# A change to a kernel

A Trainium2 kernel in raw Bass. Each change is traced through the code before it is run; then its result is given, and at the end why.

## The inputs

From the reference program:

~~~python
D_MODEL = 2048
BATCH = 1
SEQ = 256
DEPTH = 2
HEAD_DIM = 128
MIX_WIDTH = 2048
Q_BLOCK = 128
ROPE_THETA = 10000.0
EPS = 1e-6
MASKED = -1e30
FORCED = 1e9
NSA_HEADS = 8
NSA_KV_GROUPS = 2
NSA_CMP_LEN = 32
NSA_CMP_STRIDE = 16
NSA_CMP_HIDDEN = 256
NSA_SEL_LEN = 64
NSA_SEL_TOPN = 16
NSA_WINDOW = 512
DIFF_HEADS = 4
DIFF_QK_DIM = 64
DIFF_V_DIM = 128
DSA_HEADS = 12
DSA_KV_HEADS = 4
IDX_HEADS = 16
IDX_DIM = 64
DSA_TOPK_MAX = 256
MEM_HEADS = 4
MEM_LEN = 256
EVEN_SPLITS = (
    NSA_HEADS * HEAD_DIM,
    6 * NSA_KV_GROUPS * HEAD_DIM,
    NSA_HEADS * 3,
    NSA_HEADS * HEAD_DIM,
    DIFF_HEADS * 2 * DIFF_QK_DIM,
    DIFF_HEADS * 2 * DIFF_QK_DIM,
    DIFF_HEADS * DIFF_V_DIM,
    DIFF_HEADS * DIFF_V_DIM,
    MEM_HEADS * HEAD_DIM,
    MEM_HEADS * HEAD_DIM,
)
EVEN_IN = sum(EVEN_SPLITS)
ODD_IN = sum(ODD_SPLITS)
N_MIXERS = 2
N_ATTN_LAYERS = (DEPTH + N_MIXERS - 1) // N_MIXERS
N_RNN_LAYERS = DEPTH // N_MIXERS
GRID_W = 64
N_KV_HEADS = 4
CONV_W = 4
def setup_inputs(seed=0):
    out = dict(first_inputs(seed))
    for name, value in second_inputs(seed + 1).items():
        if name != "x":
            out[name + "_2"] = value
    return out
def setup_inputs(seed=0):
    import zlib
    import numpy as np
    out = dict(_drawn_inputs(seed))
    spreads = {}
    factors = {'mem_norm_gain': 8.0,
     'mem_qk_gain': 8.0,
     'nsa_qk_gain': 8.0,
     'diff_qk_gain': 4.472,
     'diff_lambda': 5.586,
     'diff_subln_gain': 4.977,
     'dsa_qk_gain': 8.0,
     'norm_mix_2': 3.554,
     'norm_ffn_2': 2.804,
     'attn_q_gain_2': 8.0,
     'attn_k_gain_2': 8.0,
     'rnn_b_a_2': 49.386,
     'rnn_b_i_2': 36.29,
     'rnn_conv_b_2': 3.407}
    for name, (base, spread) in spreads.items():
        noise = np.random.default_rng([zlib.crc32(name.encode()), seed]).standard_normal(out[name].shape)
        drawn = base * np.exp(spread * noise) if base else spread * noise
        out[name] = __import__('jax').numpy.asarray(drawn.astype(out[name].dtype))
    for name, factor in factors.items():
        out[name] = (out[name] * factor).astype(out[name].dtype)
    return out
~~~

## The kernel

This version passes the check below. Parts that the changes do not touch are left out, as marked.

~~~python
import math
from contextlib import ExitStack
import numpy as np
import concourse.bass as bass
import concourse.mybir as mybir
F32 = mybir.dt.float32
F32R = mybir.dt.float32r
BF16 = mybir.dt.bfloat16
ACT = mybir.ActivationFunctionType
ALU = mybir.AluOpType
AX = mybir.AxisListType.X
P = 128
T = 256
# ... lines 14 to 18 left out
DH = 128
NSA_H, NSA_G = 8, 2
NSA_R = NSA_H // NSA_G
DIFF_H, DIFF_D = 4, 64
# ... lines 23 to 26 left out
GQA_H, GQA_G = 16, 4
CMP_LEN, CMP_STRIDE, CMP_HID = 32, 16, 256
NCMP = (T - CMP_LEN) // CMP_STRIDE + 1
D_FF = 5632
FT = D_FF // P
CHUNK = 512
RAW = 4
# ... lines 34 to 38 left out
EVEN = dict(q=0, kc=1024, vc=1280, ks=1536, vs=1792, kw=2048, vw=2304, g=2560, z=2584,
            bq=3608, bk=4120, bv=4632, bz=5144, mq=5656, mz=6168)
# ... lines 41 to 54 left out
LAMBDA_INIT = 0.8 - 0.6 * math.exp(-0.3 * 0)
# ... lines 56 to 79 left out
    for half, tag in ((64, "128"), (32, "64")):
        put("cos" + tag, np.cos(angles(tok, half)))
        put("sin" + tag, np.sin(angles(tok, half)))
    last = np.zeros((64,), np.int64)
# ... lines 84 to 94 left out
class Signal:
    def __init__(self, ctx, nc, name, step=1):
        self.sem = ctx.enter_context(nc.semaphore(name))
        self.base = 0
        self.step = step
    def at(self, n):
        return (self.base + n) * self.step
    def advance(self, n):
        self.base += n
    def mark(self):
        return Mark(self.sem, self.base, self.step)
class Mark:
    def __init__(self, sem, base, step):
        self.sem, self.base, self.step = sem, base, step
    def at(self, n):
        return (self.base + n) * self.step
class Chain:
    def __init__(self, ctx, nc, name):
        self.sem = ctx.enter_context(nc.semaphore(name))
# ... lines 114 to 120 left out
def build(nc, i, out):
    ctx = ExitStack()
    with ctx:
# ... lines 124 to 128 left out
        def take(name, shape, dt=F32, offset=None):
# ... lines 130 to 157 left out
        e.CB, _ = take("causal_bf16", [P, P], BF16)
        e.IB, _ = take("ident_bf16", [P, P], BF16)
        e.NB, nb_off = take("topk_bias_bf16", [P, MT, T], BF16)
        e.LAM, _ = take("lambda", [P, 8])
# ... lines 162 to 184 left out
        e.turned = lambda q: e.PR[:, q % 2, (2048, 3608)[q // 2]:(2048, 3608)[q // 2] + 4 * T]
        e.PS = ctx.enter_context(nc.psum_tensor("psum", [P, 8, 512], F32))
# ... lines 187 to 199 left out
        e.s_hnorm = Signal(ctx, nc, "s_hnorm")
        e.s_roped = Signal(ctx, nc, "s_roped")
        e.s_turned = Signal(ctx, nc, "s_turned")
        e.s_quarterturned = Signal(ctx, nc, "s_quarterturned")
# ... lines 204 to 209 stand in the diff
        e.s_inverse = Signal(ctx, nc, "s_inverse")
        e.s_factor = Signal(ctx, nc, "s_factor")
        e.s_pturned = Signal(ctx, nc, "s_pturned")
        e.s_pcopied = Signal(ctx, nc, "s_pcopied")
        e.s_pv = Signal(ctx, nc, "s_pv")
        e.s_stored = Signal(ctx, nc, "s_stored")
# ... lines 216 to 226 left out
        e.s_first = Signal(ctx, nc, "s_first")
# ... lines 228 to 291 left out
        e.v_chain, e.a_chain, e.p_chain = (Chain(ctx, nc, f"s_{n}_chain") for n in ("vector", "scalar", "pool"))
# ... lines 293 to 297 left out
        flow.add(Gemm, evac="kv", prep=Summed(e, GC_MEM, [e.s_early] + [e.s_memt[b // 2] for b in range(1, 8)], STREAM), beside=Constants(e))
        even = Even(e)
        flow.add(Gemm, evac="proj", prep=Given(e, e.X[:], GC_NORM, e.s_x, [e.s_xt[b // 2] for b in range(8)], GIVEN_LEAD), post=even.heads, beside=even)
        flow.add(Gemm, evac="resid", prep=LateGated(e, even, [(EVEN["q"], EVEN["z"], 1024), (EVEN["bq"], EVEN["bz"], 512),
                                                              (EVEN["mq"], EVEN["mz"], 512)], MIXED_LEAD))
        odd = Odd(e)
        flow.add(Gemm, evac="proj", prep=Norm(e, e.X[:], GC_NORM + KT, lead=CHUNK_LEAD, quarters=(0, 1, 2)), post=odd.heads, beside=odd)
        flow.add(Gemm, evac="resid", prep=LateGated(e, odd, [(ODD["q"], ODD["z"], 1536), (ODD["mq"], ODD["mz"], 512)]))
        gqa = Gqa(e)
        flow.add(Gemm, evac="proj", prep=Norm(e, e.X[:], GC_MIX, lead=CHUNK_LEAD, quarters=(0, 1, 2)), post=gqa.heads, beside=gqa)
        proj = flow.stages[-1]
        flow.add(Gemm, evac="resid", prep=GqaTurn(e, gqa, proj), beside=GqaLate(gqa, proj.granules), order=LATE_QUARTER)
        flow.add(FfnUp, prep=Norm(e, e.X[:], GC_FFN, lead=CHUNK_LEAD, quarters=(0, 1, 2)))
        flow.add(FfnDown)
        rnn = Recurrent(e)
        flow.add(Gemm, evac="xy", prep=Norm(e, e.X[:], GC_MIX + KT, lead=HALF_LEAD), beside=rnn)
        flow.add(Gemm, evac="resid", prep=RnnTurn(e, rnn))
        flow.add(FfnUp, prep=Norm(e, e.X[:], GC_FFN + KT, lead=CHUNK_LEAD, quarters=(0, 1, 2)))
# ... lines 316 to 322 left out
        return dict(first=CHUNK, view=lambda c, q: v[:, q, :, bass.ds(c * CHUNK, CHUNK)])
    def chunked(w, chunks):
        v = w.rearrange("(q k p) n -> p q k n", p=P, k=4)
        return dict(first=chunks[0][1], chunks=chunks, view=lambda c, q: v[:, q, :, chunks[c][0]:chunks[c][0] + chunks[c][1]])
# ... lines 327 to 344 left out
def load(e, sp, g, dst, src, k=None):
    slot = k
# ... lines 347 to 349 left out
    sp.dma_start(dst, src).then_inc(e.s_load[slot].sem, 16)
# ... lines 351 to 357 left out
def arrived(e, eng, slot, rounds):
    eng.wait_ge(e.s_load[slot].sem, e.s_load[slot].at(rounds))
# ... lines 360 to 400 left out
class Stage:
# ... lines 402 to 413 left out
    def split_hi(self, act, j, slot, rounds, n=GRAN):
        e = self.e
        if not self.opening(j):
            act.wait_ge(self.load[slot].sem, self.load[slot].at(rounds))
        for b in range(2):
            if self.opening(j):
                self.prep.turn_hi(act, 0, (b,))
                if b == 0:
                    act.wait_ge(e.s_opening.sem, e.s_opening.at(1))
                    e.nc.scalar.activation(e.WH[0][:, 0:n // 4], e.RAW[0][:, 0:n // 4], ACT.Copy).then_inc(e.s_openhi.sem, 1)
                    act.wait_ge(e.s_opening_next.sem, e.s_opening_next.at(1))
                    e.nc.scalar.activation(e.WH[0][:, n // 4:n // 2], e.RAW[0][:, n // 4:n // 2], ACT.Copy).then_inc(self.hi.sem, 1)
# ... lines 426 to 432 left out
    def split_lo(self, dve, j, slot, n=GRAN, between=None):
# ... lines 434 to 458 left out
class Gemm(Stage):
    def __init__(self, e, prev, evac, prep=None, post=None, beside=None, order=()):
# ... lines 461 to 467 left out
        self.kind, self.post, self.last = evac, post, n - 1
# ... lines 469 to 474 left out
        self.evac = e.s_evac.mark()
# ... lines 476 to 483 left out
        at = 2 * ((self.first_bank + c) % 2)
# ... lines 485 to 489 left out
    def sync(self, sp):
        e = self.e
        for j, (c, q) in enumerate(self.order):
# ... lines 493 to 497 left out
            if self.opening(j):
                dst = e.RAW[0][:].rearrange("p (k n) -> p k n", n=w)
                for k, part in enumerate((e.s_opening, e.s_opening_next)):
                    sp.dma_start(dst[:, k:k + 1], self.view(c, q)[:, k:k + 1]).then_inc(part.sem, 16)
                self.prev.second(sp)
                sp.dma_start(dst[:, 2:4], self.view(c, q)[:, 2:4]).then_inc(e.s_load[0].sem, 16)
            elif not self.fetched(j):
                load(e, sp, self.g0 + j, e.RAW[j % 4][:, 0:4 * w].rearrange("p (k n) -> p k n", n=w), self.view(c, q), j % 4)
    def evacuate(self, eng, c):
# ... lines 507 to 509 left out
        if self.kind in ("proj", "xy", "kv"):
            if self.kind == "kv":
                dst = e.KV[:, c // 2][:, :, c % 2 * CHUNK:c % 2 * CHUNK + w]
            elif self.kind == "xy":
                dst = self.beside.tokens(c)
            else:
                dst = e.PR[:, :, x0:x0 + w]
# ... lines 517 to 584 left out
        for part in (self.prep, self.beside, self.post):
# ... lines 586 to 625 left out
class First(Stage):
# ... lines 627 to 631 left out
    def before_load(self, sp, j):
        e, i = self.e, self.e.i
        if j == 0:
            sp.dma_start(e.turned(0)[:, 0:2 * T], i["mem_turned"][:, 0:2 * T]).then_inc(e.s_early.sem, 16)
        if 0 < j < 4:
            sp.dma_start(e.turned(j), i["mem_turned"][:, 4 * j * T:4 * (j + 1) * T]).then_inc(e.s_memt[j].sem, 16)
        if j == 6:
            sp.dma_start(e.CT[:, P:CT_N], i["consts"][:, P:CT_N]).then_inc(e.s_const.sem, 16)
        if 8 <= j < 12:
# ... lines 641 to 645 left out
            sp.dma_start(e.turned(q), i["x_turned"][:, 4 * q * T:4 * (q + 1) * T]).then_inc(e.s_xt[q].sem, 16)
# ... lines 647 to 650 left out
    def second(self, sp):
        e = self.e
        sp.dma_start(e.turned(0)[:, 2 * T:4 * T], e.i["mem_turned"][:, 2 * T:4 * T]).then_inc(e.s_memt[0].sem, 16)
# ... lines 654 to 668 left out
class Constants:
# ... lines 670 to 685 left out
    def pool(self, pool):
# ... lines 687 to 691 left out
        for at, src in self.row_loads:
            pool.dma_start(e.G[:, at:at + src.shape[1]], src.to_broadcast([P, src.shape[1]])).then_inc(e.s_rows.sem, 16)
# ... lines 694 to 697 left out
    def scalar(self, act, s):
# ... lines 699 to 701 left out
        if s == self.LAMBDA:
            act.wait_ge(e.s_setup.sem, e.s_setup.at(1))
            nc.scalar.activation(e.LAM[:, 2:4], e.LAM[:, 0:2], ACT.Exp).then_inc(e.s_setup.sem, 1)
    def vector(self, dve, s):
        e, nc, ch = self.e, self.e.nc, self.e.v_chain
        if s == self.COPY:
# ... lines 708 to 711 left out
            ch(dve, nc.vector.tensor_copy(e.CB[:], e.CT[:, CT["causal"]:CT["causal"] + P]))
            ch(dve, nc.vector.tensor_copy(e.IB[:], e.CT[:, 0:P]))
            for at, n, f in ((GROW["mem"], DH, DH ** -0.5), (GROW["mem"] + 2 * DH, DH, DH ** -0.5),
                             (GROW["nsa"], DH, DH ** -0.5), (GROW["diff"], DIFF_D, DIFF_D ** -0.5),
                             (GROW["dsa"], DH, DH ** -0.5), (GROW["aq"], DH, DH ** -0.5),
                             (GROW["subln"], DH, 1.0 - LAMBDA_INIT)):
                ch(dve, nc.vector.tensor_scalar(e.G[:, at:at + n], e.G[:, at:at + n], float(f), None, ALU.mult))
            lam = e.G[:, GROW["lam"]:GROW["lam"] + 256].rearrange("p (a b d) -> p a b d", a=2, b=2)
            ch(dve, nc.vector.tensor_tensor(e.STAT[:, 0:128].rearrange("p (a d) -> p a d", a=2), lam[:, :, 0, :], lam[:, :, 1, :], ALU.mult))
            nc.vector.tensor_reduce(e.LAM[:, 0:2], e.STAT[:, 0:128].rearrange("p (a d) -> p a d", a=2), AX, ALU.add).then_inc(e.s_setup.sem, 1)
# ... lines 722 to 729 stand in the diff
        self.out, self.evac = e.s_out.mark(), prev.evac
        e.s_out.advance(4)
    def sync(self, sp):
        e = self.e
        dst = e.out[0].rearrange("(m p) d -> p m d", p=P)
        for part, (m, lo, hi) in enumerate(((slice(0, MT), 0, 2), (slice(0, 1), 2, 4), (slice(1, 2), 2, 3), (slice(1, 2), 3, 4))):
            cols = slice(lo * CHUNK, hi * CHUNK)
            sp.wait_ge(self.evac.sem, self.evac.at(part + 1))
            sp.dma_start(dst[:, m, cols], e.X[:, m, cols]).then_inc(self.out.sem, 16)
# ... lines 739 to 747 left out
        self.banks, self.mid_tensor, self.before = banks, mid_tensor, before
# ... lines 749 to 758 left out
class Turn:
# ... lines 760 to 763 left out
        self.turned, self.ahi, self.alo = e.s_turned.mark(), e.s_ahi.mark(), e.s_alo.mark()
# ... lines 765 to 770 left out
    def turn(self, pe, q):
        e = self.e
        for k in range(4 * q, 4 * q + 4):
            self.ready(pe, k)
            b = k // 2
            before = [x for x in range(b) if self.banks[x] == self.banks[b]]
            if k % 2 == 0 and before and before[-1] // 2 not in self.quarters:
                pe.wait_ge(self.alo.sem, self.alo.at(before[-1] + 1))
# ... lines 779 to 781 left out
            if k % 2:
                last.then_inc(self.turned.sem, 1)
# ... lines 784 to 790 left out
        if self.lead is not None and q in self.lead.mid_tensor:
            self.turn(pe, self.lead.mid_tensor[q])
    def after_tensor(self, pe, q):
        if self.lead is not None and q in self.lead.late_tensor:
# ... lines 795 to 802 left out
        if self.lead is not None and q in self.lead.late_halves:
# ... lines 804 to 811 left out
        if self.lead is not None and q in self.lead.late_halves:
# ... lines 813 to 827 left out
    def source(self, eng, b):
        eng.wait_ge(self.turned.sem, self.turned.at(b + 1 - 2 * len(self.quarters)))
# ... lines 830 to 859 left out
class Norm(Turn):
# ... lines 861 to 868 left out
    def source(self, eng, b):
        q = b // 2
        if q in self.quarters:
            eng.wait_ge(self.qturned.sem, self.qturned.at(self.quarters.index(q) + 1))
# ... lines 873 to 877 left out
    def blocks(self, dve, j):
        e = self.e
        for q, first, count in self.quarters and BLOCK_SLOTS[self.slots].get(j, ()):
            if first == 0:
                dve.wait_ge(*self.final[q])
            for n in range(first, first + count):
                rows, cols = divmod(n, 4)
                src = self.src[32 * rows:32 * rows + 32, :, q * CHUNK:(q + 1) * CHUNK].rearrange("p m (k x c) -> p m k x c", k=4, x=4)[:, :, :, cols, :]
                dst = e.XB[32 * cols:32 * cols + 32, 4 * q:4 * q + 4, :].rearrange("p k (m x t) -> p m k x t", m=MT, x=4)[:, :, :, rows, :]
# ... lines 887 to 909 left out
    def after_lo(self, dve, q):
        super().after_lo(dve, q)
        e = self.e
        if q == 3:
# ... lines 914 to 916 left out
            e.nc.vector.reciprocal(e.RS[:], self.rt).then_inc(self.scaled.sem, 1)
# ... lines 918 to 933 left out
class Summed(Given):
# ... lines 935 to 956 left out
    def sum_lo(self, dve, j):
# ... lines 958 to 962 left out
        if j == self.MEAN:
# ... lines 964 to 966 left out
            e.nc.vector.reciprocal(e.RS[:], self.rt).then_inc(self.scaled.sem, 1)
# ... lines 968 to 984 left out
        self.evac, self.chunks = prev.evac, prev.chunks
# ... lines 986 to 998 left out
def heads(view, at, n, w=DH):
    return view[:, :, at:at + n * w].rearrange("p m (h d) -> p m h d", h=n)
class Heads:
# ... lines 1002 to 1004 left out
        self.evac, self.square, self.hsquare, self.hmean, self.hroot, self.hnorm = (
            s.mark() for s in (e.s_evac, e.s_square, e.s_hsquare, e.s_hmean, e.s_hroot, e.s_hnorm))
        self.chunks = [[] for _ in chunks]
        of = lambda x: [c for c, (x0, w) in enumerate(chunks) if x0 <= x < x0 + w][0]
        for col, count, w, gain, rot in groups:
# ... lines 1010 to 1038 left out
        out, at = [], c0
# ... lines 1040 to 1053 left out
        at = 64 + (job["index"] % 5 * 3 + kind) * 16
        return self.e.STAT[:, at:at + n]
    def scalar(self, act, c, q):
        e = self.e
        jobs = self.of(c)
        if q == 1 and jobs:
            act.wait_ge(self.evac.sem, self.evac.at(c + 1))
            if jobs[0]["index"]:
                act.wait_ge(self.hmean.sem, self.hmean.at(jobs[0]["index"]))
# ... lines 1063 to 1068 left out
        if q == 2:
            for job in jobs:
                act.wait_ge(self.hmean.sem, self.hmean.at(job["index"] + 1))
                e.nc.scalar.activation(self.stat(job, 1), self.stat(job, 0), ACT.Sqrt).then_inc(self.hroot.sem, 1)
    def vector(self, dve, c, q):
        e = self.e
        ch = e.v_chain
        for job in self.of(c):
            h, w = job["v"].shape[2:]
            if q == 1:
                dve.wait_ge(self.hsquare.sem, self.hsquare.at(job["index"] + 1))
# ... lines 1080 to 1082 left out
            if q == 2:
                dve.wait_ge(self.hroot.sem, self.hroot.at(job["index"] + 1))
# ... lines 1085 to 1094 left out
    def pool(self, pool):
        e = self.e
        ch = e.p_chain
        mult = lambda out, a, b: e.nc.gpsimd.tensor_tensor(out, a, b, ALU.mult)
        for n, job in enumerate(self.jobs):
# ... lines 1100 to 1105 left out
            else:
                pool.wait_ge(self.hnorm.sem, self.hnorm.at(job["index"] + 1))
# ... lines 1108 to 1124 left out
            elif job["rot"] is not None:
                if job["gain"] is not None:
                    ch(pool, last)
                cos, sin, pairs = job["rot"]
                half = w // (2 * pairs)
# ... lines 1130 to 1171 left out
def tab(e, name, pairs, a, half, h):
    t = e.CT[:, CT[name]:CT[name] + MT * pairs * half].rearrange("p (m a d) -> p m a d", m=MT, a=pairs)[:, :, a, :]
    return t.unsqueeze(2).to_broadcast([P, MT, h, half])
class Pairs:
    TURN, VALUES, STATS = 1, 2, 304
    def __init__(self, e, turns, pairs, E, PT):
        self.e, self.turns, self.pairs, self.E, self.PT = e, turns, pairs, E, PT
        self.at = {p["slot"]: n for n, p in enumerate(pairs)}
        self.order = sorted(turns)
        self.hturned, self.hcopied, self.score, self.negmax, self.exp, self.clamped, self.inverse, self.factor, self.pturned, self.pcopied, \
# ... lines 1182 to 1192 stand in the diff
    def final(self, slot):
        return self.stored.sem, self.stored.at(1 + max(n for s, n in self.at.items() if s <= slot))
    def turned(self, x):
        k = max(k for k, s in enumerate(self.order) if x in self.turns[s]["cols"])
        return self.hcopied.sem, self.hcopied.at(k + 1)
# ... lines 1198 to 1204 stand in the diff
    def O(self, n):
        return self.e.PS[:, 6, 0:T].rearrange("p (i d) -> p i d", i=2)
# ... lines 1207 to 1217 stand in the diff
    def sync(self, sp, s):
        pass
    def pool(self, pool):
        pass
    def tensor(self, pe, s):
        e, nc = self.e, self.e.nc
        if s in self.turns:
            t, k = self.turns[s], self.order.index(s)
# ... lines 1226 to 1234 left out
        if s in self.at:
            n = self.at[s]
            p = self.pairs[n]
            for ready in p["scores"]:
# ... lines 1239 to 1246 stand in the diff
            last.then_inc(self.score.sem, 1)
        if self.VALUES and s - self.VALUES in self.at:
            n = self.at[s - self.VALUES]
            p = self.pairs[n]
            pe.wait_ge(self.pcopied.sem, self.pcopied.at(n + 1))
            if n:
# ... lines 1253 to 1259 stand in the diff
            last.then_inc(self.pv.sem, 1)
        if s - self.TURN in self.at:
            n = self.at[s - self.TURN]
# ... lines 1263 to 1269 stand in the diff
            last.then_inc(self.pturned.sem, 1)
    def scalar(self, act, s):
        e, nc = self.e, self.e.nc
        if s - 2 in self.at:
            n = self.at[s - 2]
            act.wait_ge(self.negmax.sem, self.negmax.at(n + 1))
            if n:
                act.wait_ge(self.pturned.sem, self.pturned.at(n))
            for i in range(2):
                nc.scalar.activation(self.E[:, i, 0:self.pairs[n]["keys"]], self.S(n)[:, i, :], ACT.Exp, bias=self.col(0, n)[:, i:i + 1],
                                     accum_out=self.col(1, n)[:, i:i + 1]).then_inc(self.exp.sem, 1)
        if s - 2 - self.TURN in self.at:
            n = self.at[s - 2 - self.TURN]
# ... lines 1283 to 1290 left out
    def between(self, dve, s):
        nc = self.e.nc
        if s - 2 in self.at:
            n = self.at[s - 2]
            if self.VALUES and n >= 4:
                dve.wait_ge(self.stored.sem, self.stored.at(n - 3))
            self.maxima(dve, n)
        if self.VALUES and s - 2 - self.VALUES in self.at:
            n = self.at[s - 2 - self.VALUES]
            p = self.pairs[n]
            dve.wait_ge(self.pv.sem, self.pv.at(n + 1))
            if n in self.factors:
                dve.wait_ge(self.factor.sem, self.factor.at(self.factors.index(n) + 1))
                r = self.col(4, n)
# ... lines 1305 to 1314 stand in the diff
                ins = nc.vector.scalar_tensor_tensor(p["dst"], self.O(n)[:, 1, :], r[:, 1:2], p["dst"], ALU.mult, ALU.add)
            else:
                ins = nc.vector.tensor_tensor(p["dst"], self.O(n), r.unsqueeze(2).to_broadcast([P, 2, DH]), ALU.mult)
# ... lines 1318 to 1332 stand in the diff
    QUADS, GROUPS = 4, CMP_LEN // 4
    FOLD, SECOND = (14, 22), (15, 23)
    STATS_AT = 368
    def __init__(self, e):
        c, pr, kv = EVEN, e.PR, e.KV[:, 0]
        self.e, self.heads = e, even_heads(e)
        evac = e.s_evac.mark()
        self.evac = evac
        head = lambda x, m: pr[:, m, x:x + DH]
        keys = lambda view, x: view[:, :, x:x + DH]
        turn = lambda view, x, ready, cols=None: dict(view=view[:, :, x:x + 2 * P], heads=2, ready=ready, cols=range(x, x + 2 * P) if cols is None else cols)
# ... lines 1344 to 1351 left out
        turns = {8: turn(kv, 0, [ready(None)], ()), 9: turn(kv, 256, [ready(None)], (None,)),
                 12: turn(pr, 0, [ready(0)]), 13: turn(pr, 256, [ready(0)]), 16: turn(pr, 512, [ready(512)]), 17: turn(pr, 768, [ready(512)]),
                 20: turn(pr, c["ks"], [ready(c["ks"])]), 23: turn(pr, c["kw"], [ready(c["kw"])]),
                 32: turn(pr, c["bq"], [ready(c["bq"])]), 33: turn(pr, c["bq"] + 256, [ready(c["bq"])]),
                 36: turn(pr, c["bk"], [ready(c["bk"])]), 37: turn(pr, c["bk"] + 256, [ready(c["bk"])]),
                 44: turn(pr, c["mq"], [ready(c["mq"]), (self.added.sem, self.added.at(2))]), 45: turn(pr, c["mq"] + 256, [ready(c["mq"])])}
        self.order, self.turns, self.hcopied = sorted(turns), turns, e.s_hcopied.mark()
        pairs = []
        for h in range(NSA_H):
            g = h // NSA_R * DH
            for m in range(MT):
                pairs.append(dict(slot=self.ATTEND + 2 * h + m, keys=(m + 1) * P, q=[head(h * DH, m)] * 2,
                                  k=[keys(pr, c[x] + g)[:, 0:m + 1, :] for x in ("ks", "kw")], v=[keys(pr, c[x] + g) for x in ("vs", "vw")],
# ... lines 1365 to 1380 stand in the diff
                              mask=None, scores=[self.turned(x), self.turned(None)], values=[], dst=keys(pr, x), sum=None, factor=None))
        buffers = pr[:, :, c["kc"]:c["kc"] + 512].rearrange("p j (i k) -> p j i k", i=2)
        super().__init__(e, turns, pairs, buffers[:, 0], buffers[:, 1])
        late = EVEN_CHUNKS[10][0]
        self.weights = [pr[:, :, x:x + 512] for x in (c["bz"], c["mz"], c["mq"], late + 312)]
        self.BLOCKS = pr[:, :, c["bq"]:c["bq"] + 1024].rearrange("p j (l x) -> p j l x", l=CMP_LEN)
        self.PARTS = pr[:, 0, c["bv"]:c["bv"] + 512].rearrange("p (j n) -> p j n", j=2)
        self.HIDT = pr[:, 1, c["bv"]:c["bv"] + 256].rearrange("p (j i g c) -> p j i g c", j=2, i=2, g=NSA_G)
        self.KC, self.SQ = (pr[0:64, 1, c["bv"] + x:c["bv"] + x + DH] for x in (256, 384))
# ... lines 1390 to 1419 left out
    def tensor(self, pe, s):
# ... lines 1421 to 1448 left out
        if s in self.SECOND:
# ... lines 1450 to 1454 left out
            last.then_inc(self.second.sem, 1)
# ... lines 1456 to 1458 left out
        if s == self.CHOSEN:
            pe.wait_ge(self.compressed.sem, self.compressed.at(1))
            pe.wait_ge(*self.turned(768))
# ... lines 1462 to 1468 left out
        if s == self.PROBS:
            pe.wait_ge(self.cprob.sem, self.cprob.at(1))
            pe.wait_ge(*self.turned(EVEN["kw"]))
# ... lines 1472 to 1475 left out
        if s in self.ADDED:
            (m, g), k = self.ADDED[s], sorted(self.ADDED).index(s)
            if k:
                pe.wait_ge(self.added.sem, self.added.at(k))
            if k >= 2:
                pe.wait_ge(*self.turned(EVEN["mq"] + 256))
            for r in range(NSA_R):
# ... lines 1483 to 1488 stand in the diff
        return self.EC(m).rearrange("p (r g c) -> p r g c", r=NSA_R, g=NSA_G)[:, :, :, 0:NCMP]
    def scalar(self, act, s):
        e, nc = self.e, self.e.nc
        nb = NSA_G * NCMP
        st = e.STAT[0:64, 448:452]
        super().scalar(act, s)
        if s - 1 in self.FOLD:
            j = self.FOLD.index(s - 1)
            act.wait_ge(self.group.sem, self.group.at((j + 1) * self.GROUPS))
            nc.scalar.activation(self.PARTS[:, j, :], e.PS[:, 6 - j, 0:CMP_HID], ACT.Copy).then_inc(self.parts.sem, 1)
        if s - 2 in self.FOLD:
            j = self.FOLD.index(s - 2)
# ... lines 1501 to 1504 left out
        if s == self.SECOND[0] + 2:
            act.wait_ge(self.second.sem, self.second.at(1))
# ... lines 1507 to 1514 left out
        if s == self.PROBS + 2:
            act.wait_ge(self.cturned.sem, self.cturned.at(1))
            for m in range(MT):
                nc.scalar.activation(self.ECT(m), e.PS[0:64, 6 + m, :], ACT.Copy).then_inc(self.ccopied.sem, 1)
        n = MT * DIFF_H
        if s == self.SUBLAYER:
            act.wait_ge(*super().final(self.DIFF + 7))
# ... lines 1522 to 1527 left out
        at = self.STATS_AT + (2 * k + m) * 8
        return self.e.STAT[:, at:at + 8]
    def vector(self, dve, s):
# ... lines 1531 to 1572 left out
        if s == self.SECOND[1] + 2:
            dve.wait_ge(self.second.sem, self.second.at(2))
            nc.vector.tensor_copy(e.VC[:], e.PS[0:64, 4, 128:128 + DH]).then_inc(self.compressed.sem, 1)
        shape = [P, NSA_R, NSA_G, NCMP]
# ... lines 1577 to 1622 left out
class Odd(Pairs):
    UNITS = {9: (0, 3), 10: (1, 3), 12: (0, 0), 13: (1, 0), 17: (0, 1), 18: (1, 1), 19: (0, 2), 20: (1, 2)}
    TWICE, SELECT, ATTEND, MEMORY = 9, 23, 31, 43
    def __init__(self, e):
        c, pr, kv = ODD, e.PR, e.KV[:, 1]
        self.e, self.heads = e, odd_heads(e)
        evac = e.s_evac.mark()
        head = lambda x, m: pr[:, m, x:x + DH]
        keys = lambda view, x: view[:, :, x:x + DH]
# ... lines 1632 to 1634 left out
        self.copied, self.index, self.relu, self.accumulated, self.biased = (
            s.mark() for s in (e.s_twice, e.s_index, e.s_relu, e.s_accumulated, e.s_biased))
# ... lines 1637 to 1646 left out
        values = [(evac.sem, evac.at(8))]
        pairs = []
        for h in range(0, DSA_H, 2):
            for m in range(MT):
                n = (m + 1) * P
                pairs.append(dict(slot=self.ATTEND + h + m, keys=n, q=[head(x * DH, m) for x in (h, h + 1)],
                                  k=[keys(pr, c["k"] + x // 3 * DH)[:, 0:m + 1, :] for x in (h, h + 1)],
                                  v=[keys(pr, c["v"] + x // 3 * DH) for x in (h, h + 1)], mask=(e.NB[:, m, 0:n], 0),
                                  scores=[self.turned(h * DH), self.turned(c["k"] + (h + 1) // 3 * DH), (self.biased.sem, self.biased.at(1))], values=values,
                                  dst=pr[:, m, h * DH:(h + 2) * DH].rearrange("p (i d) -> p i d", i=2), sum=None, factor=None))
        for h in range(MEM_H):
            x = c["mq"] + h * DH
            pairs.append(dict(slot=self.MEMORY + h, keys=T, q=[head(x, m) for m in range(MT)], k=[keys(kv, h * DH)] * 2, v=[keys(kv, 512 + h * DH)] * 2,
                              mask=None, scores=[self.turned(x), self.turned(None)], values=[], dst=keys(pr, x), sum=None, factor=None))
# ... lines 1661 to 1667 left out
        self.evac = evac
# ... lines 1669 to 1677 left out
    def tensor(self, pe, s):
        e, nc = self.e, self.e.nc
        super().tensor(pe, s)
        if s in self.UNITS:
# ... lines 1682 to 1684 left out
            pe.wait_ge(*self.turned(iq))
            pe.wait_ge(*self.turned(ik))
            if u:
                pe.wait_ge(self.relu.sem, self.relu.at(u))
            for a in range(2):
                for b in range(2):
                    rows = slice(64 * b, 64 * b + 64)
                    last = nc.tensor.matmul(e.PS[:, 4 + b, a * T:a * T + n].rearrange("p (m k) -> p m k", k=P), e.PR[rows, m, iq + a * P:iq + (a + 1) * P],
                                            e.PR[rows, 0:m + 1, ik:ik + P], start=True, stop=True)
            last.then_inc(self.index.sem, 1)
    def scalar(self, act, s):
        super().scalar(act, s)
        e, nc = self.e, self.e.nc
        if s - 2 in self.UNITS:
            (m, h4), u = self.UNITS[s - 2], sorted(self.UNITS).index(s - 2)
            n = (m + 1) * P
            act.wait_ge(self.index.sem, self.index.at(u + 1))
# ... lines 1702 to 1742 left out
        both = lambda step: ch(dve, [step(m) for m in range(MT)][-1])
# ... lines 1744 to 1755 left out
class Gqa(Pairs):
    SCORES, TURN, VALUES = 12, 1, None
    LATE = {26: 12, 27: 13, 28: 14, 29: 15}
    HALVES = {29: 6, 31: 7}
    def __init__(self, e):
        pr = e.PR
        self.e, self.heads = e, gqa_heads(e)
        k0, v0 = GQA_H * DH, (GQA_H + GQA_G) * DH
# ... lines 1764 to 1770 left out
        keys = lambda x: pr[:, :, x:x + DH]
        pairs = []
        for h in range(GQA_H):
            k = k0 + h // (GQA_H // GQA_G) * DH
            pairs.append(dict(slot=self.SCORES + h, keys=T, q=[pr[:, m, h * DH:(h + 1) * DH] for m in range(MT)], k=[keys(k)] * 2, mask=None,
                              scores=[self.turned(h * DH), self.turned(k0), self.turned(k0 + 256)], sum=None, factor=None))
# ... lines 1777 to 1779 left out
        self.evac, self.normed, self.tables = e.s_evac.mark(), e.s_normed.mark(), e.s_tables.mark()
# ... lines 1781 to 1787 left out
        at = kt * T + i * P
# ... lines 1789 to 1795 left out
    def values(self, pe, h, bank):
# ... lines 1797 to 1821 left out
class GqaTurn(Turn):
# ... lines 1823 to 1838 left out
    def half(self, pe, h):
# ... lines 1840 to 1844 left out
        last = self.gqa.values(pe, h, self.banks[b])
# ... lines 1846 to 1896 left out
class FfnUp(Stage):
# ... lines 1898 to 1920 left out
    def scalar(self, act):
        e = self.e
        def body(f):
            first = isinstance(f, int)
# ... lines 1925 to 1953 left out
    def turn(self, dve, f, first, count):
# ... lines 1955 to 1957 left out
        for n in range(first, first + count):
            rows, cols = divmod(n, 4)
            src = e.HID[32 * rows:32 * rows + 32, :, :].rearrange("p m (k x c) -> p m k x c", k=4, x=4)[:, :, :, cols, :]
            dst = e.HT[32 * cols:32 * cols + 32, 4 * f:4 * f + 4, :].rearrange("p k (m x t) -> p m k x t", m=MT, x=4)[:, :, :, rows, :]
# ... lines 1962 to 1968 left out
    def vector(self, dve):
        for f in range(self.n):
            for g in range(8):
                slot = 2 * (g - 2)
# ... lines 1973 to 1984 left out
    def tensor(self, pe):
        e, prep = self.e, self.prep
        def products(f, part):
            first = isinstance(f, int) and f == 0
# ... lines 1989 to 2014 left out
class FfnDown(Stage):
# ... lines 2016 to 2019 left out
        self.evac = e.s_evac.mark()
        self.part = e.s_part.mark()
# ... lines 2022 to 2029 left out
        at = KT - 4 if isinstance(j, int) and j == self.n - 1 else 0
# ... lines 2031 to 2109 left out
    def products(self, kk, h, m, hh, hl, q, s, at, first=False, final=False, part=None):
# ... lines 2111 to 2119 left out
    def tensor(self, pe):
        up = self.prev
        final = self.n - 1
        def body(j):
            hh, hl = self.tiles(j)
            for q in range(4):
                first = isinstance(j, int) and j == 0 and q == 0
# ... lines 2127 to 2144 left out
        at = lambda h, k: (2 * (2 + h) + k) % HL
# ... lines 2146 to 2161 left out
class Recurrent:
# ... lines 2163 to 2267 left out
    def vector(self, dve, s):
# ... lines 2269 to 2276 left out
        if k is not None:
            for b in range(2):
                n = 2 * k + b
                dve.wait_ge(self.centre.sem, self.centre.at(n + 1))
                for tap, shift in ((0, 2), (1, 1), (3, -1)):
                    for j in range(2):
                        at = 2 * n + j
                        dst = e.XC[:, at, max(shift, 0):T + min(shift, 0)]
# ... lines 2285 to 2348 left out
        self.evac = prev.evac
# ... lines 2350 to 2416 left out
COLUMNS = ["norm_gain", "mem_norm_gain", "norm_mix_2", "norm_ffn_2", "rnn_conv_w_2", "rnn_conv_b_2", "rnn_b_a_2", "rnn_b_i_2",
           "rnn_lambda_2", "nsa_cmp_pos"]
def columns(inputs):
    rows = [np.asarray(inputs[name]).reshape(-1, P) for name in COLUMNS] + [np.ones((1, P), np.float32)]
    return np.ascontiguousarray(np.concatenate(rows).T)
def turned(a):
    return np.ascontiguousarray(np.asarray(a)[0].reshape(T, KT, P).transpose(2, 1, 0).reshape(P, KT * T))
# ... lines 2424 to 2437 left out
~~~

## The check

Each version is built for the chip and then run in the instruction-level simulator with its race detector on. The run must end, and the outputs must be finite and agree with the reference within bounds. A version can fail by a data race, a semaphore race, a deadlock, NaN or inf, wrong values, a read of memory that it has not written, or a refusal by the build. The simulator fills memory that was never written with NaN and refuses most reads of bytes that still belong to an earlier tile.

## Change 1, to the kernel above

~~~diff
--- before.py
+++ after.py
@@ -204,6 +204,7 @@
         e.s_ahi = Signal(ctx, nc, "s_ahi")
         e.s_alo = Signal(ctx, nc, "s_alo")
         e.s_score = Signal(ctx, nc, "s_score")
+        e.s_mixed = Signal(ctx, nc, "s_mixed")
         e.s_negmax = Signal(ctx, nc, "s_negmax")
         e.s_exp = Signal(ctx, nc, "s_exp")
         e.s_clamped = Signal(ctx, nc, "s_clamped")
@@ -722,8 +723,8 @@
         if s == self.LAMBDA:
             dve.wait_ge(e.s_setup.sem, e.s_setup.at(2))
             ch(dve, nc.vector.tensor_tensor(e.LAM[:, 4:5], e.LAM[:, 3:4], e.LAM[:, 2:3], ALU.subtract))
-            for i in (6, 7):
-                nc.vector.tensor_scalar(e.LAM[:, i:i + 1], e.LAM[:, 4:5], -LAMBDA_INIT, None, ALU.add)
+            nc.vector.memset(e.LAM[:, 6:7], 1.0)
+            nc.vector.tensor_scalar(e.LAM[:, 7:8], e.LAM[:, 4:5], -LAMBDA_INIT, None, ALU.add)
 class Store(Stage):
     def __init__(self, e, prev):
         super().__init__(e, prev, 0)
@@ -1182,11 +1183,12 @@
             self.pv, self.first, self.stored = (s.mark() for s in (e.s_hturned, e.s_hcopied, e.s_score, e.s_negmax, e.s_exp, e.s_clamped, e.s_inverse,
                                                                    e.s_factor, e.s_pturned, e.s_pcopied, e.s_pv, e.s_first, e.s_stored))
         self.factors = [n for n, p in enumerate(pairs) if p["factor"] is not None]
+        self.blends, self.mixed = [n for n, p in enumerate(pairs) if p["sum"] == "mixed"], e.s_mixed.mark()
         self.sums = [n for n, p in enumerate(pairs) if p["sum"] == "pair"]
     def end(self):
         e, n = self.e, len(self.pairs)
         for s, k in ((e.s_hturned, len(self.turns)), (e.s_hcopied, len(self.turns)), (e.s_exp, 2 * n), (e.s_factor, len(self.factors)),
-                     (e.s_first, len(self.sums))):
+                     (e.s_first, len(self.sums)), (e.s_mixed, len(self.blends))):
             s.advance(k)
         for s in (e.s_score, e.s_negmax, e.s_clamped, e.s_inverse, e.s_pturned, e.s_pcopied, e.s_pv, e.s_stored):
             s.advance(n)
@@ -1198,7 +1200,11 @@
     def col(self, kind, n):
         at = self.STATS + (n % 4 * 5 + kind) * 2
         return self.e.STAT[:, at:at + 2]
+    def sides(self, n):
+        return 1 if n in self.blends else 2
     def S(self, n):
+        if n in self.blends:
+            return self.e.PS[:, 4:8, :].rearrange("p (i b) k -> p i b k", i=2)[:, :, 0, 0:self.pairs[n]["keys"]]
         return self.e.PS[:, 4, :].rearrange("p (i k) -> p i k", i=2)[:, :, 0:self.pairs[n]["keys"]]
     def TP(self, n):
         return self.e.PS[:, 5, :].rearrange("p (i k) -> p i k", i=2)[:, :, 0:self.pairs[n]["keys"]]
@@ -1207,11 +1213,14 @@
     def flipped(self, n, i, kt):
         return self.TP(n)[:, i, kt * P:(kt + 1) * P]
     def ready(self, n):
+        if n in self.blends:
+            return self.mixed.sem, self.mixed.at(self.blends.index(n) + 1)
         return self.exp.sem, self.exp.at(2 * n + 2)
     def copy(self, act, n):
         if n:
             act.wait_ge(self.pv.sem, self.pv.at(n))
-        self.e.nc.scalar.activation(self.PT[:, :, 0:self.pairs[n]["keys"]], self.TP(n), ACT.Copy).then_inc(self.pcopied.sem, 1)
+        i = slice(0, self.sides(n))
+        self.e.nc.scalar.activation(self.PT[:, i, 0:self.pairs[n]["keys"]], self.TP(n)[:, i], ACT.Copy).then_inc(self.pcopied.sem, 1)
     def maxima(self, dve, n):
         dve.wait_ge(self.score.sem, self.score.at(n + 1))
         self.e.nc.vector.tensor_reduce(self.col(0, n), self.S(n), AX, ALU.max, negate=True).then_inc(self.negmax.sem, 1)
@@ -1239,8 +1248,12 @@
                 pe.wait_ge(*ready)
             if n:
                 pe.wait_ge(self.exp.sem, self.exp.at(2 * n))
+            if n in self.blends:
+                for i in range(2):
+                    nc.tensor.matmul(self.S(n)[:, i, :].rearrange("p (m k) -> p m k", k=P), p["q"][i], p["k"][i], start=True, stop=True)
             for i in range(2):
-                last = nc.tensor.matmul(self.S(n)[:, i, :].rearrange("p (m k) -> p m k", k=P), p["q"][i], p["k"][i], start=True, stop=True)
+                if n not in self.blends:
+                    last = nc.tensor.matmul(self.S(n)[:, i, :].rearrange("p (m k) -> p m k", k=P), p["q"][i], p["k"][i], start=True, stop=True)
                 if p["mask"] is not None:
                     bias, k0 = p["mask"]
                     last = nc.tensor.matmul(self.S(n)[:, i, k0:k0 + bias.shape[-1]], e.IB[:], bias, start=False, stop=True, skip_group_check=True)
@@ -1253,7 +1266,7 @@
                 pe.wait_ge(self.stored.sem, self.stored.at(n))
             for ready in p["values"]:
                 pe.wait_ge(*ready)
-            for i in range(2):
+            for i in range(self.sides(n)):
                 for kt in range(p["keys"] // P):
                     last = nc.tensor.matmul(self.O(n)[:, i, :], self.PT[:, i, kt * P:(kt + 1) * P], p["v"][i][:, kt, :], start=(kt == 0),
                                             stop=(kt == p["keys"] // P - 1))
@@ -1263,7 +1276,7 @@
             pe.wait_ge(*self.ready(n))
             if n:
                 pe.wait_ge(self.pcopied.sem, self.pcopied.at(n))
-            for i in range(2):
+            for i in range(self.sides(n)):
                 for kt in range(self.pairs[n]["keys"] // P):
                     at = slice(kt * P, (kt + 1) * P)
                     last = nc.tensor.transpose(self.flipped(n, i, kt), self.E[:, i, at], e.CT[:, 0:P])
@@ -1305,10 +1318,8 @@
             else:
                 dve.wait_ge(self.inverse.sem, self.inverse.at(n + 1))
                 r = self.col(3, n)
-            if p["sum"] == "before":
-                dve.wait_ge(self.stored.sem, self.stored.at(n))
-                for i in range(2):
-                    ins = nc.vector.scalar_tensor_tensor(p["dst"][:, i, :], self.O(n)[:, i, :], r[:, i:i + 1], p["dst"][:, i, :], ALU.mult, ALU.add)
+            if p["sum"] == "mixed":
+                ins = nc.vector.tensor_copy(p["dst"], self.O(n)[:, 0, :])
             elif p["sum"] == "pair":
                 nc.vector.tensor_scalar(p["dst"], self.O(n)[:, 0, :], r[:, 0:1], None, ALU.mult).then_inc(self.first.sem, 1)
                 dve.wait_ge(self.first.sem, self.first.at(self.sums.index(n) + 1))
@@ -1318,15 +1329,24 @@
             ins.then_inc(self.stored.sem, 1)
     def vector(self, dve, s):
         e, nc = self.e, self.e.nc
-        if s - 2 - self.TURN in self.at:
-            n = self.at[s - 2 - self.TURN]
-            dve.wait_ge(self.exp.sem, self.exp.at(2 * n + 2))
-            nc.vector.tensor_scalar(self.col(2, n), self.col(1, n), 1e-30, None, ALU.max).then_inc(self.clamped.sem, 1)
-            dve.wait_ge(self.clamped.sem, self.clamped.at(n + 1))
-            nc.vector.reciprocal(self.col(3, n), self.col(2, n)).then_inc(self.inverse.sem, 1)
-            if n in self.factors:
-                dve.wait_ge(self.inverse.sem, self.inverse.at(n + 1))
-                nc.vector.tensor_tensor(self.col(4, n), self.col(3, n), self.pairs[n]["factor"], ALU.mult).then_inc(self.factor.sem, 1)
+        if s - 2 - self.TURN in self.at and self.at[s - 2 - self.TURN] not in self.blends:
+            self.sums_inverted(dve, self.at[s - 2 - self.TURN])
+        if s - 2 in self.at and self.at[s - 2] in self.blends:
+            n = self.at[s - 2]
+            self.sums_inverted(dve, n)
+            dve.wait_ge(self.factor.sem, self.factor.at(self.factors.index(n) + 1))
+            first, second = (self.E[:, i, 0:self.pairs[n]["keys"]] for i in range(2))
+            e.v_chain(dve, nc.vector.tensor_scalar(first, first, self.col(4, n)[:, 0:1], None, ALU.mult))
+            nc.vector.scalar_tensor_tensor(first, second, self.col(4, n)[:, 1:2], first, ALU.mult, ALU.add).then_inc(self.mixed.sem, 1)
+    def sums_inverted(self, dve, n):
+        nc = self.e.nc
+        dve.wait_ge(self.exp.sem, self.exp.at(2 * n + 2))
+        nc.vector.tensor_scalar(self.col(2, n), self.col(1, n), 1e-30, None, ALU.max).then_inc(self.clamped.sem, 1)
+        dve.wait_ge(self.clamped.sem, self.clamped.at(n + 1))
+        nc.vector.reciprocal(self.col(3, n), self.col(2, n)).then_inc(self.inverse.sem, 1)
+        if n in self.factors:
+            dve.wait_ge(self.inverse.sem, self.inverse.at(n + 1))
+            nc.vector.tensor_tensor(self.col(4, n), self.col(3, n), self.pairs[n]["factor"], ALU.mult).then_inc(self.factor.sem, 1)
 class Even(Pairs):
     COMPRESS, CHOSEN, PROBS, ATTEND, DIFF, MEMORY, SUBLAYER = 6, 18, 25, 24, 40, 48, 52
     ADDED = {42: (0, 0), 43: (1, 0), 46: (0, 1), 47: (1, 1)}
@@ -1365,16 +1385,14 @@
                                   mask=(e.CB[:], m * P), scores=[self.turned(h * DH), self.turned(c["kw"]), (self.compressed.sem, self.compressed.at(2))],
                                   values=[(evac.sem, evac.at(6)), (self.ccopied.sem, self.ccopied.at(2))], dst=head(h * DH, m), sum="pair",
                                   factor=pr[:, m, c["g"] + 3 * h + 1:c["g"] + 3 * h + 3]))
-        for h in range(0, DIFF_H, 2):
-            q, k, v = ([c[x] + (h + i) * DH for i in range(2)] for x in ("bq", "bk", "bv"))
+        halves = [slice(part * DIFF_D, (part + 1) * DIFF_D) for part in range(2)]
+        for h in range(DIFF_H):
+            q, k, v = (c[x] + h * DH for x in ("bq", "bk", "bv"))
             for m in range(MT):
-                for part in range(2):
-                    rows = slice(part * DIFF_D, (part + 1) * DIFF_D)
-                    pairs.append(dict(slot=self.DIFF + 2 * h + 2 * m + part, keys=(m + 1) * P, q=[pr[rows, m, x:x + DH] for x in q],
-                                      k=[pr[rows, 0:m + 1, x:x + DH] for x in k], v=[keys(pr, x) for x in v], mask=(e.CB[:], m * P),
-                                      scores=[self.turned(q[0]), self.turned(k[0])], values=[(evac.sem, evac.at(9))],
-                                      dst=pr[:, m, q[0]:q[0] + 2 * DH].rearrange("p (i d) -> p i d", i=2), sum="before" if part else None,
-                                      factor=e.LAM[:, 6:8] if part else None))
+                pairs.append(dict(slot=self.DIFF + 2 * h + m, keys=(m + 1) * P, q=[pr[rows, m, q:q + DH] for rows in halves],
+                                  k=[pr[rows, 0:m + 1, k:k + DH] for rows in halves], v=[keys(pr, v)], mask=(e.CB[:], m * P),
+                                  scores=[self.turned(q), self.turned(k)], values=[(evac.sem, evac.at(9))],
+                                  dst=pr[:, m, q:q + DH], sum="mixed", factor=e.LAM[:, 6:8]))
         for h in range(MEM_H):
             x = c["mq"] + h * DH
             pairs.append(dict(slot=self.MEMORY + h, keys=T, q=[head(x, m) for m in range(MT)], k=[keys(kv, h * DH)] * 2, v=[keys(kv, 512 + h * DH)] * 2,
@@ -1483,6 +1501,8 @@
                 last = nc.tensor.matmul(e.PS[:, 7, r * DH:(r + 1) * DH], self.ECT(m)[32 * g:32 * g + NCMP, r * P:(r + 1) * P],
                                         e.VC[32 * g:32 * g + NCMP, :], start=True, stop=True)
             last.then_inc(self.cvalues.sem, 1)
+    def O(self, n):
+        return self.e.PS[:, 6, T:2 * T].rearrange("p (i d) -> p i d", i=2)
     def CS(self, m):
         return self.e.PS[:, 6, m * T:(m + 1) * T].rearrange("p (r g c) -> p r g c", r=NSA_R, g=NSA_G)
     def used(self, m):
~~~

### Trace

1. The hunks, in order.
- A new semaphore `s_mixed`.
- `LAM`: column 6 becomes a memset of 1.0; column 7 keeps `LAM[4] - LAMBDA_INIT`.
- `Pairs.__init__` and `end`: a `blends` list, a `mixed` mark, and its advance.
- `sides`, and `S(n)` for blends: a view of PSUM banks 4 to 7.
- `ready` and `copy`: blends wait on `mixed` and copy one side.
- Score matmuls: for blends both starts come first, then the masks.
- PV and transposes: `sides(n)` trips.
- Store: "before" is replaced by a `tensor_copy` for "mixed".
- `vector`: inversion moves to a helper; blends scale and mix `E` in place.
- `Even` pairs: each differential pair is one head and one m, with its two parts as sides.
- `Even.O`: bank 6, columns 256 to 511.

2. Arithmetic. `LAM[4]` is `LAM[3] - LAM[2]`, so column 7 is minus lambda. `col(4)` becomes (r0, -lambda·r1), and the mixed tile is E0·r0 - lambda·E1·r1. One product with the head's V gives the differential result. The old form added the two parts after V. The values agree. The memset writes column 6 long before slot 42 reads it, on the same engine, with many chained operations between. Column 4 is still passed through `ch`.

3. Counts. NSA gives pairs 0 to 15 at slots 24 to 39. The new loop gives `40 + 2*h + m`, slots 40 to 47, pairs 16 to 23. Memory follows with 24 to 27. There were eight differential pairs before too, so `final(self.DIFF + 7)` still names slot 47. `factors` grows to 24 and its advance uses `len(self.factors)`. `blends` is 16 to 23, and `mixed.at(index + 1)` runs from 1 to 8, one increment each. Does every stage have a `mixed` mark? It is set in the shared constructor with the other marks. Closed.

4. Shapes. `PS[:, 4:8, :]` with `i=2` gives i=0 banks 4,5 and i=1 banks 6,7. Index 0 on b leaves bank 4 and bank 6, columns 0 to keys-1 (128 or 256). `halves` gives rows 0 to 63 and 64 to 127, which are different row tiles. The Trainium skill (PSUM) says that different row tiles may not write one bank at the same time, so two banks are used. Each mask follows its start in its own bank: bank 4 start, bank 6 start, bank 4 add, bank 6 add. No start clears bits between a start and its add. `O(n)[:, 0, :]` is [128, 128] and matches `dst`. `copy` uses a slice 0:1 on both operands.

5. Do the in-place writes on `E` race? `exp.at(2n+2)` precedes them. The first write goes through `v_chain`; the second waits for it by the chain and increments `mixed`. The transposes wait on `mixed`. The next exp waits `pturned.at(n)` for its own n, so it follows the transposes of the preceding pair. Closed by `act.wait_ge(self.pturned.sem, self.pturned.at(n))`.

6. Is there a cycle? Take n=20, slot 44. The tensor engine at 44 issues S(20), PV(18), T(19). T(19) needs `mixed` of 19, written by the vector engine in iteration 45, which needs exp(19), which needs `negmax` of 19 (iteration 45) and T(18) (slot 43). T(18) needs `mixed` of 18 from iteration 44. Each step goes back one pair. The order of `between` and `vector` in an iteration, and the split buffers, are left out. In the printed lines no cycle appears.

7. Does dropping the `stored.at(n)` wait of the "before" branch lose an order? That wait protected a sum of two pairs into one `dst`. Each `dst` is now written once, over q columns whose scores have been taken. Closed.

8. Bank 6 is the new shared place. It holds S side 1 (columns 0 to 255) and O (columns 256 to 511). No bytes overlap. The Trainium skill (PSUM) gives the rule by bank and quadrant: two engines on one bank × 32-partition quadrant collide even at disjoint columns. Both regions cover all 128 partitions, so order must be found between engines.

9. Accesses to bank 6 around pair n:
- tensor: S(n), PV(n-2), T(n-1), S(n+1);
- vector: maxima(n-1), store(n-3), ..., maxima(n), store(n-2);
- scalar: exp(n-1), copy(n-2), exp(n).

Store(n-3) stands after maxima(n-1) in the same `between`, since one uses `s - 2` and the other `s - 2 - self.VALUES`.

10. First trip, n=16, slot 40. Before S(16) the tensor engine waits on its `scores` turns and on `exp.at(32)`, exp(15). Exp(15) waits for `negmax` of 15 and T(14). Does either imply that the read of O(13) has ended? Store(13) is issued by `between` at 41 after maxima(15). Maxima(15) releases exp(15) and so S(16), while store(13) may still be reading bank 6. The wait covering it, `pe.wait_ge(self.stored.sem, self.stored.at(n))` with n=14, stands before PV(14), after S(16). S(16) side 1 can therefore write bank 6 beside the vector read of O(13). Nothing orders them.

11. Middle trip, n=20. S(20) increments `score`, releasing maxima(20), which reads banks 4 and 6. PV(18) comes next on the tensor queue. It waits `pcopied.at(19)` and `stored.at(18)`, and neither follows maxima(20). PV(18) writes columns 256 to 383 of bank 6 with no edge to that read, in either direction: maxima(20) waits only `score.at(21)`, which precedes PV(18).

12. Other pairs in bank 6. Exp(20) waits `pturned.at(20)`, T(19), which follows PV(18) on a queue whose matmuls complete in program order by the Trainium skill (PSUM), so that pair is ordered. PV(19) follows S(21), which waits `exp.at(42)`; ordered. Exp(20) side 1 against store(18) is two reads in one bank from two engines, both released after maxima(20); also unordered. Last trip, n=23, repeats step 11 with PV(21).

13. The old layout kept S in bank 4, TP in 5 and O in 6, so the old waits protected a bank each. The ADDED products use bank 7, which the b=0 view never touches. NSA and memory pairs keep S in bank 4; among themselves their moved O is ordered by `pcopied`, `stored` and `pv` as before.

14. Weighing: arithmetic, counts, shapes and the `E` handshake close. What remains is bank 6, where the missing edge of step 10 exists for pair 16 and that of step 11 for every blended pair. They are faults if the detector applies the bank rule; by bytes alone nothing overlaps and the version would come out right. The printed code adds no wait for the sharing, so the forecast is a bank conflict reported as a data race, with a pass as the main alternative.

Verdict before the run: it fails with a data race (chance of passing: 42 in 100).

### Result

The version failed with a data race.

~~~text
PsumBankConflict: PSUM bank conflict (core 0): PE WRITE(psum) and the earlier DVE READ(psum) both use PSUM bank 6, partitions 0-31, and nothing orders them: the earlier instruction is DVE instruction #323 and engine PE is only synchronized with DVE instructions through #321.
Prior Instruction I-4934 : DVE TensorScalarPtr wait:S[s_first]>=14 out=[dt.float32@proj_64_set+7448:[[13360, 128], [1, 128]]] in=[dt.float32@psum_set+3456:[[4096, 128], [1, 128]], dt.float32@stats_70_set+323:[[512, 128], [1, 1]], dt.float32@proj_64_set+7448:[[13360, 128], [1, 128]]] op0=AluOpType.mult reverse0=False op1=AluOpType.add reverse1=False apply_transpose=False is_tensor_scalar_addr=False is_scalar_tensor_tensor=True is_tensor_tensor_scan=False negate_second_output=False  update:S[s_stored]++1
Current Instruction I-11162 :  PE Matmult out=[dt.float32@psum_set+3072:[[4096, 128], [1, 128]]] in=[dt.float32@proj_64_set+859160:[[13360, 64], [1, 128]], dt.float32@proj_64_set+858648:[[13360, 64], [1, 128]]] start_tensor_calc=True stop_tensor_calc=True tile_size=(64, 128) tile_position=(64, 0) 
~~~

## Trying a fix

Step 10 found this: the PE write at `psum_set+3072` is `S(16)` side 1 in bank 6, and the DVE read with `S[s_first]>=14` is store 13 of `O(13)`. A repair that leaves S side 1 and O in bank 6 must also order steps 11 and 12, including the `exp` and store reads. Issuing PV before S reuses existing waits.

~~~diff
--- before.py
+++ after.py
@@ -1242,4 +1242,17 @@
                     last = nc.tensor.transpose(e.PS[:, 7, j * P:(j + 1) * P], t["view"][:, m, h * P:(h + 1) * P], e.CT[:, 0:P])
             last.then_inc(self.hturned.sem, 1)
+        if self.VALUES and s - self.VALUES in self.at:
+            n = self.at[s - self.VALUES]
+            p = self.pairs[n]
+            pe.wait_ge(self.pcopied.sem, self.pcopied.at(n + 1))
+            if n:
+                pe.wait_ge(self.stored.sem, self.stored.at(n))
+            for ready in p["values"]:
+                pe.wait_ge(*ready)
+            for i in range(self.sides(n)):
+                for kt in range(p["keys"] // P):
+                    last = nc.tensor.matmul(self.O(n)[:, i, :], self.PT[:, i, kt * P:(kt + 1) * P], p["v"][i][:, kt, :], start=(kt == 0),
+                                            stop=(kt == p["keys"] // P - 1))
+            last.then_inc(self.pv.sem, 1)
         if s in self.at:
             n = self.at[s]
@@ -1259,17 +1272,4 @@
                     last = nc.tensor.matmul(self.S(n)[:, i, k0:k0 + bias.shape[-1]], e.IB[:], bias, start=False, stop=True, skip_group_check=True)
             last.then_inc(self.score.sem, 1)
-        if self.VALUES and s - self.VALUES in self.at:
-            n = self.at[s - self.VALUES]
-            p = self.pairs[n]
-            pe.wait_ge(self.pcopied.sem, self.pcopied.at(n + 1))
-            if n:
-                pe.wait_ge(self.stored.sem, self.stored.at(n))
-            for ready in p["values"]:
-                pe.wait_ge(*ready)
-            for i in range(self.sides(n)):
-                for kt in range(p["keys"] // P):
-                    last = nc.tensor.matmul(self.O(n)[:, i, :], self.PT[:, i, kt * P:(kt + 1) * P], p["v"][i][:, kt, :], start=(kt == 0),
-                                            stop=(kt == p["keys"] // P - 1))
-            last.then_inc(self.pv.sem, 1)
         if s - self.TURN in self.at:
             n = self.at[s - self.TURN]
@@ -1289,4 +1289,6 @@
             if n:
                 act.wait_ge(self.pturned.sem, self.pturned.at(n))
+            if n in self.blends:
+                act.wait_ge(self.stored.sem, self.stored.at(n - 1))
             for i in range(2):
                 nc.scalar.activation(self.E[:, i, 0:self.pairs[n]["keys"]], self.S(n)[:, i, :], ACT.Exp, bias=self.col(0, n)[:, i:i + 1],
~~~

PV(n-2) now waits for store(n-3) and precedes S(n), so both S(n) and maxima(n) follow. PV(n-1) waits for copy(n-1), likely queued behind exp(n). The new scalar wait orders store(n-2) before exp(n). The copies and stores awaited belong to pairs before n, so likely no cycle appears. Risks are an ordering in left-out lines and a detector that counts bank 5 inside the strided view of `S`; a pass remains more likely. Chance of passing: 77 in 100.

The patched version passed the check.

The pass bears out the new order, though the patched version was not run on a chip. The patch cures the fault and keeps the change. It adds more order than needed: every `Pairs` stage with `VALUES` now issues PV before S, unblended pairs too, so S no longer overlaps that slot's copy or preceding store. Placing copy(n-1) behind exp(n) guessed at left-out lines. No run tested the hunks alone, so no run shows whether the check asks for the scalar wait; by the bank rule, which counts two reads too, exp(n) needs it against store(n-2).

## Why change 1 failed

The deciding rule comes from the Trainium skill (PSUM) and the message: two engines must be ordered by bank × quadrant, not by bytes. Before the change S stood in bank 4 and O in bank 6, so `exp.at(2 * n)` covered the scores and the waits before PV covered O. A run on a chip would go wrong if the accesses overlapped in time: the skill measured `PSUM_COLLISION` and wrong reads for a TensorE write against a VectorE read, at disjoint columns too.

The trace in hindsight. Step 10 decided it.

Step 9 is false where it lists under "Accesses to bank 6" the entries "T(n-1)" and "copy(n-2)": `TP` is bank 5, so those two touch bank 5. The finding does not depend on them.

Step 11 is false where it says that maxima(20) "waits only `score.at(21)`". `between` also waits `self.stored.at(n - 3)` before it, here `stored.at(17)`, which is store(16). Store(16) does not follow PV(18), so the missing edge stands.

The doubt of step 14 is settled: the checker does object to disjoint columns of one bank. The pairs of steps 11 and 12, PV(18) against maxima(20) and exp(20) against store(18), were not reported. The patched version orders both: PV(18) comes before S(20) on the tensor queue, and exp(20) waits `stored.at(19)`, which is store(18).

Step 6 left the order of `between` and `vector` open, because those lines are left out.

To carry over. When a change moves a PSUM tile into a bank that another tile already uses, list every engine's accesses to that bank and find what orders each cross-engine pair that shares a 32-partition quadrant, even where the columns are disjoint.
